# A change to a kernel

A Trainium2 kernel in raw Bass. Each change is traced through the code before it is run; then its result is given, and at the end why.

## The inputs

From the reference program:

~~~python
D_MODEL = 1024
BATCH = 1
SEQ = 512
DEPTH = 2
DEC_BATCH = 8
DEC_SEQ = 4
PAST_LEN = 4096
PAGE_SIZE = 128
HEAD_DIM = 64
SSD_WIDTH = D_MODEL // 2
SSD_HEADS = SSD_WIDTH // HEAD_DIM
SSD_HEAD_DIM = HEAD_DIM
SSD_GROUPS = 2
SSD_STATE = 128
SSD_CONV = 4
SSD_CONV_CH = SSD_WIDTH + 2 * SSD_GROUPS * SSD_STATE
SSD_CHUNK = 128
GLA_WIDTH = D_MODEL // 4
GLA_HEADS = GLA_WIDTH // HEAD_DIM
GLA_DV = HEAD_DIM
GLA_DK = HEAD_DIM // 2
GLA_GATE_RANK = 16
GLA_TAU = 16.0
GLA_CHUNK = 64
MLA_WIDTH = D_MODEL - SSD_WIDTH - GLA_WIDTH
MLA_HEADS = MLA_WIDTH // HEAD_DIM
MLA_NOPE = HEAD_DIM
MLA_ROPE = HEAD_DIM // 2
MLA_DV = HEAD_DIM
MLA_Q_LORA = 192
MLA_KV_LORA = 128
MLA_SCALE = (MLA_NOPE + MLA_ROPE) ** -0.5
ROPE_THETA = 10000.0
Q_BLOCK = 128
D_FF = 2816
FFN_CONV = 3
PLE_DIM = 256
DN_ALPHA = (2 * DEPTH) ** 0.25
DN_BETA = (8 * DEPTH) ** -0.25
IN_COLS = sum(IN_SPLITS)
kernel_name = "hymba_ssd_gla_mla_deepnorm_step"
~~~

The reference program's inputs, by name, type and shape:

~~~text
x_prompt: float32 [1, 512, 1024]
x_sample: float32 [8, 4, 1024]
cache_kv_latent: float32 [2, 320, 128, 128]
cache_k_rope: float32 [2, 320, 128, 32]
state_ssm: float32 [2, 8, 8, 64, 128]
state_ssm_conv: float32 [2, 8, 3, 1024]
state_gla: float32 [2, 8, 4, 32, 64]
state_ffn_conv: float32 [2, 8, 2, 2816]
page_table: int32 [8, 32]
p_prompt: float32 [2, 1, 512, 256]
p_sample: float32 [2, 8, 4, 256]
ln_in_g: float32 [1024]
ln_in_b: float32 [1024]
w_in: float32 [2, 1024, 2680]
ssd_conv_w: float32 [2, 4, 1024]
ssd_conv_b: float32 [2, 1024]
ssd_dt_bias: float32 [2, 8]
ssd_a_log: float32 [2, 8]
ssd_d: float32 [2, 8]
ssd_norm_g: float32 [2, 512]
gla_gate_w: float32 [2, 16, 128]
gla_gate_b: float32 [2, 128]
gla_norm_g: float32 [2, 64]
mla_q_norm_g: float32 [2, 192]
mla_w_uq: float32 [2, 192, 384]
mla_kv_norm_g: float32 [2, 128]
mla_w_uk: float32 [2, 128, 4, 64]
mla_w_uv: float32 [2, 128, 4, 64]
w_out: float32 [2, 1024, 1024]
ln1_g: float32 [2, 1024]
ln1_b: float32 [2, 1024]
ffn_w_up: float32 [2, 1024, 5632]
ffn_conv_w: float32 [2, 3, 2816]
ffn_conv_b: float32 [2, 2816]
ffn_w_down: float32 [2, 2816, 1024]
ple_w_proj: float32 [2, 256, 1024]
ple_w_gate: float32 [2, 1024, 1024]
ln2_g: float32 [2, 1024]
ln2_b: float32 [2, 1024]
~~~

## The kernel

This version passes the check below. Parts that the changes do not touch are left out, as marked.

~~~python
from contextlib import ExitStack
import concourse.bass as bass
from concourse import mybir
F32 = mybir.dt.float32
F32R = mybir.dt.float32r
I32 = mybir.dt.int32
U32 = mybir.dt.uint32
ALU = mybir.AluOpType
ACT = mybir.ActivationFunctionType
AX = mybir.AxisListType
P = 128
D = 1024
SEQ, NSEQ, LDEC = 512, 8, 4
DEPTH = 2
NS = NSEQ * LDEC
T = SEQ + NS
HALF = T // 2
KD = D // P
PT = SEQ // P
TT = PT + 1
# ... lines 21 to 27 left out
SCALE_MLA = (64 + 32) ** -0.5
ALPHA = (2 * DEPTH) ** 0.25
SH, SP_, SN = 8, 64, 128
# ... lines 31 to 38 left out
J_Z, J_Q, J_K, J_V, J_R, J_CQ, J_CKV, J_KR, J_KS, J_MISC = 0, 4, 5, 6, 8, 10, 11, 12, 13, 14
# ... lines 40 to 51 left out
CONST, NCONST = const_layout()
def host_constants():
    import numpy as np
    c = np.zeros((P, NCONST), np.float32)
    def put(name, a):
        lo, hi = CONST[name]
# ... lines 58 to 104 left out
def build(nc, a, o):
    pe, dve, act, pool = nc.tensor, nc.vector, nc.scalar, nc.gpsimd
    ctx = ExitStack()
    with ctx:
# ... lines 109 to 120 left out
        def sem(name):
            s = scopes[1].enter_context(nc.semaphore(name))
            this_stage.append(s)
            return s
# ... lines 125 to 137 left out
        proj = big[:, 0:15 * T].rearrange("p (j t) -> p j t", j=15)
# ... lines 139 to 143 left out
        mixT = sb("mixT", [P, KD, T])
        arena = sb("arena", [P, 2 * (RUN * R + RUN * RD)])
# ... lines 146 to 148 left out
        hst = sb("hst", [P, 512])
# ... lines 150 to 156 left out
        ps = ctx.enter_context(nc.psum_tensor("ps", [P, 8, 512], F32))
# ... lines 158 to 164 left out
        def C(name, rows=P):
            lo, hi = CONST[name]
            return cst[0:rows, lo:hi]
        ident = C("ident")
        sel = C("sel").rearrange("p (h m) -> p h m", h=4)
        def halves(bank, rows=P):
            return ps[0:rows, bank:bank + 2, 0:HALF]
        def two(ap):
            return ap.rearrange("p (h t) -> p h t", h=2)
        def col(k, row):
            return par[:, k, row:row + 1]
        W_CONV, B_CONV, G1, B1, G2, B2, ROW_A, ROW_B = 24, 28, 29, 30, 31, 32, 33, 34
# ... lines 177 to 185 left out
        def store(eng, dst, src):
            eng.dma_start(dst, src).then_inc(stored, 16)
            stores[0] += 16
        def start_load(eng, slot, pieces):
            for dst, src in pieces:
                eng.dma_start(dst, src).then_inc(ring_full[slot], 16)
# ... lines 192 to 251 left out
        def high_x(dst, src, s_high):
            for k in range(KD):
                act.activation(dst[:, k], src[:, k], ACT.Copy).then_inc(s_high, 1)
        def low_x(e, dst, src, high, s_high, s_low):
            for k in range(KD):
                e.wait_ge(s_high, k + 1)
                dve.tensor_tensor(dst[:, k], src[:, k], high[:, k].bitcast(F32), ALU.subtract).then_inc(s_low, 1)
# ... lines 259 to 268 left out
        def layer_norm(tag, gain, bias):
            new_stage()
            s_mean, s_ctr, s_sq, s_var, s_rstd, s_nrm, s_out = (
                sem(f"{tag}_{n}") for n in ("mean", "ctr", "sq", "var", "rstd", "nrm", "out"))
            sq = arena[:, 0:KD * T].rearrange("p (j t) -> p j t", j=KD)
            rstd = arena[:, KD * T:(KD + 1) * T]
            lv = arena[:, (KD + 1) * T:(KD + 2) * T]
            with nc.Block() as block:
# ... lines 277 to 290 left out
                def _(e):
                    e.wait_ge(s_mean, 1)
                    for k in range(KD):
                        dve.tensor_tensor(two(xT[:, k]), two(xT[:, k]), halves(0), ALU.subtract).then_inc(s_ctr, 1)
# ... lines 295 to 300 left out
                def _(e):
                    for k in range(KD):
                        e.wait_ge(s_ctr, k + 1)
                        act.activation(sq[:, k], xT[:, k], ACT.Square).then_inc(s_sq, 1)
                    e.wait_ge(s_var, 1)
                    act.activation(two(lv), halves(2), ACT.Ln, bias=C("eps_ln"))
                    e.drain()
                    act.activation(rstd, lv, ACT.Exp, scale=-0.5).then_inc(s_rstd, 1)
                    for k in range(KD):
                        e.wait_ge(s_nrm, k + 1)
                        act.activation(xT[:, k], xT[:, k], ACT.Identity, bias=bias(k)).then_inc(s_out, 1)
# ... lines 312 to 315 left out
        s_const, s_x, s_pg = sem("const_in"), sem("x_in"), sem("pages_in")
        s_tr, s_ev, s_idx = sem("x_transposed"), sem("x_kept"), sem("idx_ready")
        with nc.Block() as block:
# ... lines 319 to 324 left out
            def _(e):
# ... lines 326 to 335 left out
                e.wait_ge(s_tr, 2 * TT + 1)
                act.activation(lncol, ps[:, 6, 0:16].rearrange("p (k r) -> p k r", k=KD), ACT.Copy).then_inc(s_ev, 1)
                e.wait_ge(s_tr, 2 * TT + 2)
                act.activation(pagef[:, 32:40], ps[0:32, 7, 0:NSEQ], ACT.Copy).then_inc(s_ev, 1)
                e.wait_ge(s_ev, 2 * TT + 2)
            @block.tensor
            def _(e):
# ... lines 343 to 357 left out
                pe.transpose(ps[0:32, 7, 0:NSEQ], pagef[0:NSEQ, 0:32], ident[0:NSEQ, 0:NSEQ]).then_inc(s_tr, 1)
                e.wait_ge(s_ev, 2 * TT + 2)
                pe.matmul(ps[:, 7, 0:NSEQ], C("pgsel", 32), pagef[:, 32:40], start=True, stop=True).then_inc(s_tr, 1)
            @block.vector
            def _(e):
# ... lines 363 to 365 left out
                e.wait_ge(s_tr, 2 * TT + 3)
                dve.tensor_scalar(idx[:, :], ps[:, 7, 0:NSEQ], 4.0, C("quarter"), ALU.mult, ALU.add).then_inc(s_idx, 1)
# ... lines 368 to 376 left out
        dt_, la, cum, etot, wdt, tv, te = (sm(40 + 40 * i) for i in range(7))
# ... lines 378 to 383 left out
        with nc.Fori(0, DEPTH) as L:
            rows_a = mixT[:, :, :].rearrange("p j t -> p (j t)")[0:35, 0:D]
            s_rows, s_ptr, s_pev, s_w = sem("rows_in"), sem("par_transposed"), sem("par_kept"), sem("small_weights_in")
            with nc.Block() as block:
                @block.sync
                def _(e):
                    n = 0
                    for dst, src in [
# ... lines 392 to 407 left out
                        e.dma_start(dst, src, allow_slow_non_contiguous=True).then_inc(s_rows, 16)
# ... lines 409 to 413 left out
                def _(e):
# ... lines 415 to 434 left out
                    e.drain()
# ... lines 436 to 452 left out
            s_kept, s_cnv, s_xc = sem("proj_kept"), sem("conv_done"), sem("conv_silu")
            s_seed, s_rtr, s_rev = sem("conv_seeded"), sem("convrows_transposed"), sem("convrows_kept")
# ... lines 455 to 457 left out
            s_craw = sem("convrows_packed")
            s_wh, s_wl, s_xh, s_xl = (sem(f"in_{n}") for n in ("w_high", "w_low", "x_high", "x_low"))
            crow_s = arena[0:24, 3072:4096]
            with nc.Block() as block:
# ... lines 462 to 494 left out
                def _(e):
# ... lines 496 to 502 left out
                    for i, (t, c0, w, kind, j) in enumerate(PROJ_TILES):
# ... lines 504 to 513 left out
                        else:
                            dst = proj[0:w, j if kind != "z" else J_Z + j]
# ... lines 516 to 524 left out
                    e.drain()
# ... lines 526 to 541 left out
                def _(e):
                    low_x(e, xl_in, xT, xh_in, s_xh, s_xl)
                    dve.memset(F[:, :, 0:3], 0.0).then_inc(s_seed, 1)
                    for k in range(KD):
                        dve.tensor_copy(F[:, k, 3 + SEQ:].rearrange("p (b r) -> p b r", b=NSEQ)[:, :, 0:3],
                                        par[:, k, 0:24].rearrange("p (b r) -> p b r", b=NSEQ)).then_inc(s_seed, 1)
                    e.wait_ge(s_seed, 1 + KD)
                    for k in range(KD):
# ... lines 550 to 553 left out
                        dve.tensor_scalar(ac, F[:, k, 0:FO], col(k, W_CONV), col(k, B_CONV), ALU.mult, ALU.add)
                        for w in range(1, 4):
                            e.drain()
                            last = dve.scalar_tensor_tensor(out=ac, in0=F[:, k, w:w + FO], scalar=col(k, W_CONV + w),
                                                            in1=ac, op0=ALU.mult, op1=ALU.add)
                        last.then_inc(s_cnv, 1)
                    e.wait_ge(s_cnv, KD)
            new_stage()
            n_all = [(c * P, P) for c in range(PT)] + [(SEQ, NS)]
            s_dtt, s_dts, s_dte, s_cum, s_cumk = (sem(f"dt_{n}") for n in ("raw", "step", "exp", "cum", "kept"))
            s_tok, s_xw, s_bt, s_sc, s_ms, s_bc, s_dm, s_ec, s_e, s_se, s_cp, s_y, s_yev, s_u, s_hst = (
                sem(f"ssd_{n}") for n in ("tok", "xw", "bt", "scores", "masked", "cumrow", "diff", "expcum", "decay",
                                          "weighted", "cdecay", "y", "y_kept", "update", "state"))
# ... lines 567 to 579 stand in the diff
            st = Ff[:, 0:4096].rearrange("p (q n) -> p q n", q=32)
            finbuf = arena[:, 9728:10240]
            with nc.Block() as block:
                @block.sync
                def _(e):
                    for b in range(NSEQ):
                        e.dma_start(st[:, 4 * b:4 * b + 4, :],
                                    a["state_ssm"][L, b].rearrange("(g h) p n -> (h p) g n", h=2)).then_inc(s_stin, 16)
                    e.wait_ge(s_fink, 1)
                    store(e, o["ssm_prompt"][L, 0].rearrange("(g h) p n -> (h p) g n", h=2),
                          finbuf.rearrange("p (g n) -> p g n", g=4))
                    e.wait_ge(s_upk, 32)
# ... lines 592 to 594 left out
                def _(e):
                    for j, (t0, n) in enumerate(n_all):
                        last = pe.transpose(ps[0:n, 7, 32 * j:32 * j + 32], proj[M_DT:M_DT + 32, J_MISC, t0:t0 + n],
                                            ident[M_DT:M_DT + 32, M_DT:M_DT + 32])
                    last.then_inc(s_dtt, 1)
                    e.wait_ge(s_dts, 3)
                    la4 = la[:, 0:PT, :].rearrange("p j h -> p (j h)")
                    pe.matmul(ps[:, 7, 160:192], C("tri"), la4, start=True, stop=True)
                    pe.matmul(ps[:, 7, 192:224], C("ones"), la4, start=True, stop=True)
                    pe.matmul(ps[0:NS, 7, 224:232], C("trib", NS), la[0:NS, PT, :], start=True, stop=True)
# ... lines 605 to 611 stand in the diff
                            e.wait_ge(s_bt, c)
                        for k in range(4):
                            pe.transpose(ps[0:n, 0, k * P:(k + 1) * P], xc[:, k, cols], ident)
                        for k in range(2):
                            last = pe.transpose(ps[0:n, 1, k * P:(k + 1) * P], xc[:, 4 + k, cols], ident)
                        last.then_inc(s_tok, 1)
                        if c:
                            e.wait_ge(s_ms, c)
                        for g in range(2):
                            last = pe.matmul(ps[0:n, 2, g * n:(g + 1) * n], xc[:, 4 + g, cols], xc[:, 6 + g, cols],
                                             start=True, stop=True)
                        last.then_inc(s_sc, 1)
                        if c:
                            e.wait_ge(s_dm, c)
                            e.wait_ge(s_ec, c)
                        tri = C("tri") if n == P else C("trib", NS)
                        for h in range(SH):
# ... lines 629 to 634 stand in the diff
                        if c < PT:
# ... lines 636 to 647 stand in the diff
                        e.wait_ge(s_bt, c + 1)
# ... lines 649 to 665 stand in the diff
                            c0 = (h // 2) * NS + b * LDEC
# ... lines 667 to 703 stand in the diff
                    e.wait_ge(s_dtt, 1)
                    raw = ps[:, 7, 0:160].rearrange("p (j h) -> p j h", j=TT)
                    dve.tensor_tensor(tv[:, 0:PT, :], raw[:, 0:PT, 0:8], dtb.unsqueeze(1).to_broadcast([P, PT, 8]),
                                      ALU.add)
                    dve.tensor_tensor(tv[0:NS, PT, :], raw[0:NS, PT, 0:8], dtb[0:NS], ALU.add)
                    e.drain()
                    dve.scalar_tensor_tensor(out=te, in0=tv, scalar=-1.0, in1=tv, op0=ALU.mult, op1=ALU.max
                                             ).then_inc(s_dts, 1)
                    e.wait_ge(s_dte, 1)
                    dve.scalar_tensor_tensor(out=dt_, in0=tv, scalar=0.0, in1=te, op0=ALU.max, op1=ALU.add
                                             ).then_inc(s_dts, 1)
                    e.wait_ge(s_dts, 2)
                    dve.scalar_tensor_tensor(out=la, in0=dt_, scalar=-1.0,
                                             in1=aexp.unsqueeze(1).to_broadcast([P, TT, 8]),
                                             op0=ALU.mult, op1=ALU.mult).then_inc(s_dts, 1)
                    e.wait_ge(s_cum, 1)
                    for j, rows, src in [(slice(0, PT), P, slice(160, 192)), (slice(PT, TT), NS, slice(224, 232))]:
                        w = src.stop - src.start
                        dve.tensor_copy(cum[0:rows, j, :], ps[0:rows, 7, src].rearrange("p (j h) -> p j h", h=8))
                        dve.tensor_copy(etot[0:rows, j, :],
                                        ps[0:rows, 7, src.start + (32 if w == 32 else 8):
                                           src.stop + (32 if w == 32 else 8)].rearrange("p (j h) -> p j h", h=8))
                    e.drain()
                    dve.tensor_tensor(te, etot, cum, ALU.subtract).then_inc(s_cumk, 1)
# ... lines 728 to 747 stand in the diff
                        if c:
                            e.wait_ge(s_e, c)
                        for h in range(SH):
# ... lines 751 to 796 stand in the diff
                    act.activation(te, te, ACT.Exp, scale=-1.0)
                    e.drain()
                    act.activation(te, te, ACT.Ln, bias=1.0).then_inc(s_dte, 1)
                    e.wait_ge(s_cumk, 1)
                    act.activation(te, te, ACT.Exp).then_inc(s_cumk, 1)
                    act.activation(etot, etot, ACT.Exp).then_inc(s_cumk, 1)
# ... lines 803 to 811 stand in the diff
                        for g in range(2):
                            last = act.activation(EC[:, 4 * g:4 * g + 4],
                                                  ps[:, 3 + g, 0:4 * n].rearrange("p (h t) -> p h t", h=4), ACT.Exp)
                        last.then_inc(s_ec, 1)
# ... lines 816 to 854 stand in the diff
            s_lg, s_lu, s_ls, s_le, s_b, s_d, s_ex, s_q = (
                sem(f"gla_{n}") for n in ("logit", "logit_kept", "abs", "softplus", "cumsum", "rest", "exps", "qk"))
            s_gs, s_df, s_ge, s_pk, s_pr, s_at, s_ab, s_vt, s_vk, s_vm, s_gu, s_st, s_o, s_ok = (
                sem(f"glat_{n}") for n in ("state_in", "diff", "decay", "times_k", "times_q", "att", "att_spread",
                                           "tok", "tok_kept", "vmask", "update", "states", "out", "out_kept"))
            s_gq, s_gm, s_gr, s_gn = (sem(f"glan_{n}") for n in ("squared", "sumsq", "rstd", "normed"))
            gl, gb, geb, ged, gqs, gke = (arena[:, i * T:(i + 1) * T] for i in range(6))
            gqm = arena[:, 6 * T:10 * T].rearrange("p (h t) -> p h t", h=4)
            gp = [arena[:, 5440:7488], arena[:, 7488:9536]]
# ... lines 864 to 871 left out
            NCH = SEQ // GC
            b_tok, b_att, b_upd, b_out = (2, 6), (3, 7), (4, 0), (5, 1)
            gtiles = [(j * P, P, GC) for j in range(PT)] + [(SEQ, NS, LDEC)]
            with nc.Block() as block:
# ... lines 876 to 884 left out
                def _(e):
# ... lines 886 to 890 left out
                    def tokens(j):
                        t0, n, cw = gtiles[j]
# ... lines 893 to 896 left out
                        pe.transpose(ps[0:n, b_tok[j % 2], 256:384], gke[:, t0:t0 + n], ident).then_inc(s_vt, 1)
                    tokens(0)
                    for j, (t0, n, cw) in enumerate(gtiles):
                        nch, i2 = n // cw, j % 2
# ... lines 901 to 941 left out
                    sq = arena[:, 5440:5440 + 2 * T].rearrange("p (k t) -> p k t", k=2)
# ... lines 943 to 948 left out
                def _(e):
                    e.wait_ge(s_lg, 1)
                    act.activation(two(gl), halves(0), ACT.Identity, bias=par[:, 5, ROW_A:ROW_A + 1]).then_inc(s_lu, 1)
                    e.wait_ge(s_ls, 1)
                    act.activation(geb, ged, ACT.Exp, scale=-1.0)
                    e.drain()
                    act.activation(ged, geb, ACT.Ln, bias=1.0).then_inc(s_le, 1)
# ... lines 956 to 959 left out
                    act.activation(gat[:, NCH:NCH + NSEQ],
                                   gb[:, SEQ:T].rearrange("p (c i) -> p c i", i=LDEC)[:, :, LDEC - 1],
                                   ACT.Exp).then_inc(s_ex, 1)
                    e.wait_ge(s_d, 1)
                    act.activation(ged, ged, ACT.Exp).then_inc(s_ex, 1)
                    def decays(j):
                        t0, n, cw = gtiles[j]
                        e.wait_ge(s_df, j + 1)
                        act.activation(gp[j % 2][:, 0:n * cw], gp[j % 2][:, 0:n * cw], ACT.Exp).then_inc(s_ge, 1)
                    def tokens(j):
                        n, i2 = gtiles[j][1], j % 2
# ... lines 971 to 973 left out
                        act.activation(gvt[i2][0:n], ps[0:n, b_tok[i2], 0:256], ACT.Copy).then_inc(s_vk, 1)
                        act.activation(gkt[i2][0:n], ps[0:n, b_tok[i2], 256:384], ACT.Copy).then_inc(s_vk, 1)
# ... lines 976 to 989 left out
                    e.wait_ge(s_ok, TT)
                    e.wait_ge(s_at, TT)
                    act.activation(arena[:, 5440:5440 + 2 * T], mixT[:, 4:6, :].rearrange("p j t -> p (j t)"),
                                   ACT.Square).then_inc(s_gq, 1)
                    e.wait_ge(s_gm, 1)
                    rst = arena[:, 7488:7488 + 2 * T].rearrange("p (k t) -> p k t", k=2)
                    for k in range(2):
                        act.activation(two(rst[:, k]), halves(2 * k), ACT.Ln, bias=C("eps_rms"))
                    e.drain()
                    act.activation(rst, rst, ACT.Exp, scale=-0.5).then_inc(s_gr, 1)
                @block.vector
                def _(e):
# ... lines 1002 to 1006 left out
                    e.drain()
                    dve.tensor_scalar(gl, gl, 1.0 / 16.0, None, ALU.mult)
                    e.drain()
                    dve.tensor_tensor_scan(out=gb, data0=C("reset"), data1=gl, initial=0.0, op0=ALU.mult,
                                           op1=ALU.add).then_inc(s_b, 1)
# ... lines 1012 to 1018 left out
                    dve.tensor_scalar(gqs, proj[:, J_Q], 32 ** -0.5, None, ALU.mult).then_inc(s_q, 1)
# ... lines 1020 to 1022 left out
                    e.drain()
# ... lines 1024 to 1028 left out
                    dve.tensor_tensor(gke, proj[:, J_K], ged, ALU.mult).then_inc(s_q, 1)
                    def differences(j):
                        t0, n, cw = gtiles[j]
# ... lines 1032 to 1039 left out
                        e.drain()
                        dve.tensor_scalar(g, g, 0.0, None, ALU.min).then_inc(s_df, 1)
                    def times_queries(j):
                        t0, n, cw = gtiles[j]
# ... lines 1044 to 1049 left out
                    def states(j):
                        e.wait_ge(s_gu, j + 1)
                        u3 = ps[:, b_upd[j % 2], :].rearrange("p (c v) -> p c v", c=8)
                        if j < PT:
                            for c in range(8):
                                g = 8 * j + c
                                e.wait_ge(s_st, 1 + g)
                                dve.scalar_tensor_tensor(out=gS[:, g + 1, :], in0=gS[:, g, :],
                                                         scalar=gat[:, g:g + 1], in1=u3[:, c, :],
                                                         op0=ALU.mult, op1=ALU.add).then_inc(s_st, 1)
                        else:
# ... lines 1061 to 1064 left out
                            dve.tensor_tensor(gSn, gSn, u3, ALU.add).then_inc(s_st, 1)
                    def spread(j):
                        t0, n, cw = gtiles[j]
# ... lines 1068 to 1086 left out
                    rst = arena[:, 7488:7488 + 2 * T].rearrange("p (k t) -> p k t", k=2)
# ... lines 1088 to 1091 left out
                    e.drain()
# ... lines 1093 to 1096 left out
                def _(e):
                    def times_keys(j):
                        t0, n, cw = gtiles[j]
# ... lines 1100 to 1105 left out
                    def values_by_chunk(j):
                        n, i2 = gtiles[j][1], j % 2
# ... lines 1108 to 1111 left out
                        pool.tensor_tensor(gVm[i2][0:n], gvt[i2][0:n].unsqueeze(1).to_broadcast([n, 8, 256]),
                                           cm.unsqueeze(2).to_broadcast([n, 8, 256]), ALU.mult).then_inc(s_vm, 1)
# ... lines 1114 to 1121 left out
            s_mq, s_ms2, s_ml, s_mr, s_mn, s_qp, s_qk, s_kr, s_lq, s_lk, s_rq = (
                sem(f"mla_{n}") for n in ("squared", "sumsq", "ln", "rstd", "normed", "q_prod", "q_kept", "k_rope",
                                          "lat_prod", "lat_kept", "q_rope"))
            s_ct, s_ck, s_s, s_mk, s_mx, s_p, s_pn, s_pt, s_ptk, s_pv, s_ol, s_yo, s_yk = (
                sem(f"mlap_{n}") for n in ("tok", "tok_kept", "scores", "masked", "max", "exp", "probs", "probs_tr",
# ... lines 1127 to 1150 left out
            with nc.Block() as block:
# ... lines 1152 to 1164 left out
                def _(e):
# ... lines 1166 to 1196 left out
                    for j in range(TT):
                        n = P if j < PT else NS
                        dst = ps[0:n, 4, j * P:(j + 1) * P] if j < PT else ps[0:n, 5, 0:P]
# ... lines 1200 to 1241 left out
                def _(e):
# ... lines 1243 to 1264 left out
                    for i, (qt, h) in enumerate(steps):
# ... lines 1266 to 1269 left out
                        act.activation(Pp[:, i % 2, 0:nk], ps[:, i % 2, 0:nk], ACT.Exp, bias=stat[:, i, 1:2],
                                       scale=SCALE_MLA, accum_out=stat[:, i, 2:3]).then_inc(s_p, 1)
# ... lines 1272 to 1343 left out
            with nc.Block() as block:
# ... lines 1345 to 1353 left out
                def _(e):
# ... lines 1355 to 1372 left out
                    def scores(b):
                        sb_ = 4 - 3 * (b % 2)
                        for g in range(9):
# ... lines 1376 to 1391 left out
                            pe.matmul(ps[:, sb_, 64 * g1:64 * g1 + 64], krs[:, b % 2, g1, :],
                                      qbd[:, b].rearrange("p t q -> p (t q)"), start=(g1 == 0), stop=False,
                                      skip_group_check=True)
                            e.wait_ge(s_ttk, n + 1)
                            for q in range(4):
                                t = 4 * g1 + q
                                last = pe.matmul(ps[:, sb_, 16 * t:16 * t + 16], kvT[:, n % 4, q * P:(q + 1) * P],
                                                 qls[:, b].rearrange("p h l -> p (h l)"), start=False, stop=True,
                                                 skip_group_check=True)
# ... lines 1401 to 1491 left out
                def _(e):
# ... lines 1493 to 1519 left out
                    def normed(b):
                        e.wait_ge(s_zp, b + 1)
                        dve.reciprocal(rz, ps[0:16, 7, 0:1])
                        e.drain()
                        dve.tensor_scalar(olq[:, b, :], ps[0:16, 6, 0:R], rz, None, ALU.mult).then_inc(s_yl, 1)
# ... lines 1525 to 1595 left out
            with nc.Block() as block:
# ... lines 1597 to 1613 left out
                def _(e):
                    def transposed_rows():
                        e.wait_ge(s_pin, 32)
                        for j in range(TT):
                            n = P if j < PT else NS
                            for k in range(2):
                                dst = ps[:, k, j * P:j * P + n] if j < PT else ps[:, 2, k * NS:(k + 1) * NS]
# ... lines 1621 to 1947 left out
~~~

## The check

Each version is built for the chip and then run in the instruction-level simulator with its race detector on. The run must end, and the outputs must be finite and agree with the reference within bounds. A version can fail by a data race, a semaphore race, a deadlock, NaN or inf, wrong values, a read of memory that it has not written, or a refusal by the build. The simulator fills memory that was never written with NaN and refuses most reads of bytes that still belong to an earlier tile.

## Change 1, to the kernel above

~~~diff
--- before.py
+++ after.py
@@ -567,13 +567,20 @@
             s_stin, s_sttr, s_stk, s_bm, s_dc, s_dck, s_up, s_upk, s_fin, s_fink = (
                 sem(f"ssds_{n}") for n in ("state_in", "state_tr", "state_kept", "bmask", "dcol", "dcol_kept",
                                            "update", "updated", "final", "final_kept"))
-            s_dx = sem("ssds_decay_spread")
+            s_dx, s_stu = sem("ssds_decay_spread"), sem("ssds_state_used")
             s_zy, s_ysq, s_yms, s_yln, s_yrs, s_yn = (
                 sem(f"ssdn_{n}") for n in ("gated", "squared", "sumsq", "ln", "rstd", "normed"))
-            Xdt, wX, Btok = arena[:, 0:512], arena[:, 512:1024], arena[:, 1024:1280]
+            Xdt, wX, Btok = ([arena[:, lo:lo + w], arena[:, odd:odd + w]] for lo, odd, w in (
+                (0, 6656, 512), (512, 7168, 512), (1024, 7680, 256)))
             mS = arena[:, 1280:1536]
             def a8(lo, n):
                 return arena[:, lo:lo + 8 * n].rearrange("p (h t) -> p h t", h=SH)
+            SE_at, Cp_at = (4608, 7936), (5632, 8960)
+            gsq = arena[:, 3328:3328 + 4 * T].rearrange("p (j t) -> p j t", j=4)
+            grs = arena[:, 2176:2176 + 2 * T].rearrange("p (g t) -> p g t", g=2)
+            parts = [slice(0, SEQ), slice(SEQ, T)]
+            def sums(part, g):
+                return ps[:, (2, 6)[g], :] if part == 0 else ps[:, 7, 64 + g * NS:64 + (g + 1) * NS]
             hTs = arena[:, 6656:7680].rearrange("p (j m) -> p j m", j=2)
             Bm = arena[0:NS, 7680:9728].rearrange("p (b m) -> p b m", b=NSEQ)
             dcol = small[:, 320:352].rearrange("p (h b) -> p h b", h=4)
@@ -605,7 +612,8 @@
                     pe.matmul(ps[0:NS, 7, 232:240], C("blk", NS), la[0:NS, PT, :], start=True, stop=True).then_inc(
                         s_cum, 1)
                     e.wait_ge(s_cumk, 4)
-                    for c, (t0, n) in enumerate(n_all):
+                    def tokens_and_scores(c):
+                        t0, n = n_all[c]
                         cols = slice(t0, t0 + n)
                         if c:
                             e.wait_ge(s_xw, c)
@@ -629,6 +637,11 @@
                             last = pe.matmul(ps[:, 3 + h // 4, (h % 4) * n:(h % 4 + 1) * n],
                                              la[0:n, c, h:h + 1].to_broadcast([n, P]), tri, start=True, stop=True)
                         last.then_inc(s_bc, 1)
+                    tokens_and_scores(0)
+                    for c, (t0, n) in enumerate(n_all):
+                        i2 = c % 2
+                        if c < PT:
+                            tokens_and_scores(c + 1)
                         e.wait_ge(s_xw, c + 1)
                         e.wait_ge(s_se, c + 1)
                         e.wait_ge(s_cp, c + 1)
@@ -636,12 +649,12 @@
                             e.wait_ge(s_hst, c + 1)
                         if c:
                             e.wait_ge(s_yev, c)
-                        SE, Cp = a8(4608, n), a8(5632, n)
+                        SE, Cp = a8(SE_at[i2], n), a8(Cp_at[i2], n)
                         for h in range(SH):
                             q = 64 * (h % 2)
                             dst = ps[q:q + 64, 5, (h // 2) * n:(h // 2 + 1) * n]
-                            last = pe.matmul(dst, Xdt[0:n, 64 * h:64 * h + 64], SE[0:n, h], start=(c < PT or h < 2),
-                                             stop=False, skip_group_check=True)
+                            last = pe.matmul(dst, Xdt[i2][0:n, 64 * h:64 * h + 64], SE[0:n, h],
+                                             start=(c < PT or h < 2), stop=False, skip_group_check=True)
                             if c < PT:
                                 last = pe.matmul(dst, hst[:, 64 * h:64 * h + 64], Cp[:, h], start=False, stop=True,
                                                  skip_group_check=True)
@@ -649,17 +662,47 @@
                         if c < PT:
                             last.then_inc(s_y, 1)
                             for g in range(2):
-                                last = pe.matmul(ps[:, 6, g * 256:(g + 1) * 256], Btok[:, g * P:(g + 1) * P],
-                                                 wX[:, g * 256:(g + 1) * 256], start=True, stop=True)
+                                last = pe.matmul(ps[:, 6, g * 256:(g + 1) * 256], Btok[i2][:, g * P:(g + 1) * P],
+                                                 wX[i2][:, g * 256:(g + 1) * 256], start=True, stop=True)
                             last.then_inc(s_u, 1)
-                    Cp = a8(5632, NS)
-                    e.wait_ge(s_stin, 16 * NSEQ)
-                    for b in range(NSEQ):
+                    e.wait_ge(s_hst, PT + 1)
+                    for k in range(4):
+                        last = pe.transpose(ps[:, 6, k * P:(k + 1) * P], hst[:, k * P:(k + 1) * P], ident)
+                    last.then_inc(s_fin, 1)
+                    e.wait_ge(s_dx, 1)
+                    for g in range(4):
+                        last = pe.matmul(ps[:, 7, 8 * g:8 * g + 8],
+                                         arena[0:NS, 2560 + g * P:2560 + (g + 1) * P],
+                                         C("firstm", NS), start=True, stop=True)
+                    last.then_inc(s_dc, 1)
+                    def states_across(b):
                         if b >= 2:
                             e.wait_ge(s_stk, b - 1)
                         for k in range(4):
                             last = pe.transpose(ps[:, 3 + b % 2, k * P:(k + 1) * P], st[:, 4 * b + k, :], ident)
                         last.then_inc(s_sttr, 1)
+                    def update(i):
+                        bh, g = i // 4, i % 4
+                        if i >= 2:
+                            e.wait_ge(s_upk, 4 * (i - 1))
+                        pe.matmul(ps[:, i % 2, :].rearrange("p (b n) -> p b n", b=4), wX[0][0:NS, g * P:(g + 1) * P],
+                                  Bm[:, 4 * bh:4 * bh + 4, (g // 2) * P:(g // 2 + 1) * P],
+                                  start=True, stop=True).then_inc(s_up, 1)
+                    def sums_of_squares(part):
+                        for g in range(2):
+                            for k in range(2):
+                                last = pe.matmul(sums(part, g), C("ones"), gsq[:, 2 * g + k, parts[part]],
+                                                 start=(k == 0), stop=(k == 1))
+                        last.then_inc(s_yms, 1)
+                    Cp = a8(Cp_at[0], NS)
+                    e.wait_ge(s_stin, 16 * NSEQ)
+                    states_across(0)
+                    e.wait_ge(s_bm, 1)
+                    for b in range(NSEQ):
+                        if b + 1 < NSEQ:
+                            states_across(b + 1)
+                        if b >= 4:
+                            update(b - 4)
                         e.wait_ge(s_stk, b + 1)
                         for h in range(SH):
                             q = 64 * (h % 2)
@@ -667,37 +710,18 @@
                             last = pe.matmul(ps[q:q + 64, 5, c0:c0 + LDEC],
                                              hTs[:, b % 2, 64 * h:64 * h + 64], Cp[:, h, b * LDEC:(b + 1) * LDEC],
                                              start=False, stop=True, skip_group_check=True)
-                    last.then_inc(s_y, 1)
-                    e.wait_ge(s_hst, PT + 1)
-                    for k in range(4):
-                        last = pe.transpose(ps[:, 0, k * P:(k + 1) * P], hst[:, k * P:(k + 1) * P], ident)
-                    last.then_inc(s_fin, 1)
-                    e.wait_ge(s_dx, 1)
-                    for g in range(4):
-                        last = pe.matmul(ps[:, 7, 8 * g:8 * g + 8],
-                                         arena[0:NS, 2560 + g * P:2560 + (g + 1) * P],
-                                         C("firstm", NS), start=True, stop=True)
-                    last.then_inc(s_dc, 1)
-                    e.wait_ge(s_bm, 1)
-                    for i in range(8):
-                        g, bh = i // 2, i % 2
-                        if i < 2:
-                            e.wait_ge(s_stk, NSEQ)
-                        else:
-                            e.wait_ge(s_upk, 4 * (i - 1))
-                        pe.matmul(ps[:, 3 + i % 2, :].rearrange("p (b n) -> p b n", b=4),
-                                  wX[0:NS, g * P:(g + 1) * P],
-                                  Bm[:, 4 * bh:4 * bh + 4, (g // 2) * P:(g // 2 + 1) * P],
-                                  start=True, stop=True).then_inc(s_up, 1)
-                    sq = arena[:, 0:4 * T].rearrange("p (j t) -> p j t", j=4)
-                    e.wait_ge(s_ysq, 1)
-                    for g in range(2):
-                        for h in range(2):
-                            for k in range(2):
-                                last = pe.matmul(ps[:, 2 * g + h, 0:HALF], C("ones"),
-                                                 sq[:, 2 * g + k, h * HALF:(h + 1) * HALF],
-                                                 start=(k == 0), stop=(k == 1))
-                    last.then_inc(s_yms, 1)
+                        last.then_inc(s_stu if b < NSEQ - 1 else s_y, 1)
+                        if b == 3:
+                            e.wait_ge(s_fink, 1)
+                            e.wait_ge(s_ysq, 1)
+                            sums_of_squares(0)
+                    update(4)
+                    update(5)
+                    e.wait_ge(s_dck, 1)
+                    e.wait_ge(s_ysq, 2)
+                    sums_of_squares(1)
+                    update(6)
+                    update(7)
                 @block.vector
                 def _(e):
                     dve.memset(hst[:, :], 0.0).then_inc(s_hst, 1)
@@ -728,20 +752,23 @@
                     e.wait_ge(s_cumk, 3)
                     dve.tensor_tensor(wdt, te, dt_, ALU.mult).then_inc(s_cumk, 1)
                     e.wait_ge(s_cumk, 4)
-                    for c, (t0, n) in enumerate(n_all):
-                        cols = slice(t0, t0 + n)
-                        dm, E, SE = a8(1536, n), a8(2560, n), a8(4608, n)
+                    def weighted_tokens(c):
+                        t0, n = n_all[c]
+                        i2 = c % 2
+                        dm = a8(1536, n)
                         e.wait_ge(s_tok, c + 1)
-                        if c:
-                            e.wait_ge(s_u, c)
+                        if c >= 2:
+                            e.wait_ge(s_u, c - 1)
                         x3 = ps[0:n, 0, :].rearrange("p (h d) -> p h d", h=SH)
-                        for dst, w in ((Xdt, dt_), (wX, wdt)):
+                        for dst, w in ((Xdt[i2], dt_), (wX[i2], wdt)):
                             last = dve.tensor_tensor(dst[0:n].rearrange("p (h d) -> p h d", h=SH), x3,
                                                      w[0:n, c, :].unsqueeze(2).to_broadcast([n, SH, 64]), ALU.mult)
                         last.then_inc(s_xw, 1)
                         e.wait_ge(s_sc, c + 1)
                         mask = (C("tri") if n == P else C("trib", NS)).unsqueeze(1).to_broadcast([n, 2, n])
                         m3 = mS[0:n, 0:2 * n].rearrange("p (g t) -> p g t", g=2)
+                        if c:
+                            e.wait_ge(s_se, c)
                         dve.tensor_tensor(m3, ps[0:n, 2, 0:2 * n].rearrange("p (g t) -> p g t", g=2), mask, ALU.mult
                                           ).then_inc(s_ms, 1)
                         e.wait_ge(s_bc, c + 1)
@@ -751,46 +778,72 @@
                             last = dve.tensor_scalar(dm[0:n, h], ps[0:n, 3 + h // 4, (h % 4) * n:(h % 4 + 1) * n],
                                                      cum[0:n, c, h:h + 1], 0.0, ALU.subtract, ALU.min)
                         last.then_inc(s_dm, 1)
+                    def decayed_scores(c):
+                        n = n_all[c][1]
+                        E, SE = a8(2560, n), a8(SE_at[c % 2], n)
+                        m3 = mS[0:n, 0:2 * n].rearrange("p (g t) -> p g t", g=2)
                         e.wait_ge(s_e, c + 1)
                         e.wait_ge(s_ms, c + 1)
+                        if c >= 2:
+                            e.wait_ge(s_y, c - 1)
                         for g in range(2):
                             last = dve.tensor_tensor(SE[0:n, 4 * g:4 * g + 4], E[0:n, 4 * g:4 * g + 4],
                                                      m3[:, g].unsqueeze(1).to_broadcast([n, 4, n]), ALU.mult)
                         last.then_inc(s_se, 1)
+                    def output(c):
+                        t0, n = n_all[c]
+                        cols = slice(t0, t0 + n)
                         e.wait_ge(s_y, c + 1)
                         for k in range(4):
                             last = dve.scalar_tensor_tensor(out=mixT[:, k, cols], in0=xc[:, k, cols],
                                                             scalar=col(k, ROW_B), in1=ps[:, 5, k * n:(k + 1) * n],
                                                             op0=ALU.mult, op1=ALU.add)
                         last.then_inc(s_yev, 1)
-                        if c < PT:
-                            h3 = hst[:, :].rearrange("p (h d) -> p h d", h=SH)
-                            dve.tensor_tensor(h3, h3, etot[:, c, :].unsqueeze(2).to_broadcast([P, SH, 64]), ALU.mult)
-                            e.wait_ge(s_u, c + 1)
-                            e.drain()
-                            dve.tensor_tensor(hst[:, :], hst[:, :], ps[:, 6, :], ALU.add).then_inc(s_hst, 1)
+                    def gated(part):
+                        e.wait_ge(s_yev, (PT, TT)[part])
+                        dve.tensor_tensor(mixT[:, 0:4, parts[part]], mixT[:, 0:4, parts[part]],
+                                          proj[:, J_Z:J_Z + 4, parts[part]], ALU.mult).then_inc(s_zy, 1)
+                    def normed(part):
+                        e.wait_ge(s_yrs, part + 1)
+                        for k in range(4):
+                            dve.scalar_tensor_tensor(out=mixT[:, k, parts[part]], in0=mixT[:, k, parts[part]],
+                                                     scalar=col(k, ROW_A), in1=grs[:, k // 2, parts[part]],
+                                                     op0=ALU.mult, op1=ALU.mult).then_inc(s_yn, 1)
+                    h3 = hst[:, :].rearrange("p (h d) -> p h d", h=SH)
+                    weighted_tokens(0)
+                    decayed_scores(0)
+                    for c in range(PT):
+                        weighted_tokens(c + 1)
+                        output(c)
+                        dve.tensor_tensor(h3, h3, etot[:, c, :].unsqueeze(2).to_broadcast([P, SH, 64]), ALU.mult)
+                        e.wait_ge(s_u, c + 1)
+                        e.drain()
+                        dve.tensor_tensor(hst[:, :], hst[:, :], ps[:, 6, :], ALU.add).then_inc(s_hst, 1)
+                        decayed_scores(c + 1)
+                    e.wait_ge(s_se, TT)
                     dve.tensor_copy(arena[0:NS, 2560:3072].rearrange("p (h d) -> p h d", h=SH),
                                     etot[0:NS, PT, :].unsqueeze(2).to_broadcast([NS, SH, 64])).then_inc(s_dx, 1)
+                    gated(0)
                     e.wait_ge(s_dck, 1)
-                    for i in range(8):
-                        g, bh = i // 2, i % 2
+                    def updated(i):
+                        bh, g = i // 4, i % 4
                         e.wait_ge(s_up, i + 1)
+                        if i % 4 == 0:
+                            e.wait_ge(s_sttr, 4 * (bh + 1))
                         for q in range(4):
                             b = 4 * bh + q
                             dve.scalar_tensor_tensor(out=st[:, 4 * b + g, :], in0=st[:, 4 * b + g, :],
-                                                     scalar=dcol[:, g, b:b + 1],
-                                                     in1=ps[:, 3 + i % 2, q * P:(q + 1) * P],
+                                                     scalar=dcol[:, g, b:b + 1], in1=ps[:, i % 2, q * P:(q + 1) * P],
                                                      op0=ALU.mult, op1=ALU.add).then_inc(s_upk, 1)
-                    e.wait_ge(s_yev, TT)
-                    dve.tensor_tensor(mixT[:, 0:4, :], mixT[:, 0:4, :], proj[:, J_Z:J_Z + 4, :], ALU.mult
-                                      ).then_inc(s_zy, 1)
-                    e.wait_ge(s_yrs, 1)
-                    rst = arena[:, 4 * T:6 * T].rearrange("p (g t) -> p g t", g=2)
-                    for k in range(4):
-                        dve.scalar_tensor_tensor(out=mixT[:, k, :], in0=mixT[:, k, :], scalar=col(k, ROW_A),
-                                                 in1=rst[:, k // 2, :], op0=ALU.mult, op1=ALU.mult
-                                                 ).then_inc(s_yn, 1)
-                    e.wait_ge(s_yn, 4)
+                    for i in range(4):
+                        updated(i)
+                    output(PT)
+                    gated(1)
+                    normed(0)
+                    for i in range(4, 8):
+                        updated(i)
+                    normed(1)
+                    e.wait_ge(s_yn, 8)
                 @block.scalar
                 def _(e):
                     e.wait_ge(s_dts, 1)
@@ -803,9 +856,9 @@
                     for c, (t0, n) in enumerate(n_all):
                         dm, E, EC = a8(1536, n), a8(2560, n), a8(3584, n)
                         e.wait_ge(s_tok, c + 1)
-                        if c:
-                            e.wait_ge(s_u, c)
-                        act.activation(Btok[0:n], ps[0:n, 1, 0:256], ACT.Copy).then_inc(s_bt, 1)
+                        if c >= 2:
+                            e.wait_ge(s_u, c - 1)
+                        act.activation(Btok[c % 2][0:n], ps[0:n, 1, 0:256], ACT.Copy).then_inc(s_bt, 1)
                         e.wait_ge(s_dm, c + 1)
                         if c:
                             e.wait_ge(s_cp, c)
@@ -816,39 +869,49 @@
                         if c:
                             e.wait_ge(s_se, c)
                         act.activation(E[0:n], dm[0:n], ACT.Exp).then_inc(s_e, 1)
-                    for b in range(NSEQ):
-                        e.wait_ge(s_sttr, b + 1)
-                        act.activation(hTs[:, b % 2, :], ps[:, 3 + b % 2, :], ACT.Copy).then_inc(s_stk, 1)
                     e.wait_ge(s_fin, 1)
-                    act.activation(finbuf, ps[:, 0, :], ACT.Copy
-                                   ).then_inc(s_fink, 1)
+                    act.activation(finbuf, ps[:, 6, :], ACT.Copy).then_inc(s_fink, 1)
                     e.wait_ge(s_dc, 1)
                     act.activation(dcol, ps[:, 7, 0:32].rearrange("p (g b) -> p g b", g=4), ACT.Copy
                                    ).then_inc(s_dck, 1)
-                    e.wait_ge(s_zy, 1)
-                    e.wait_ge(s_up, 8)
-                    sq = arena[:, 0:4 * T]
-                    act.activation(sq, mixT[:, 0:4, :].rearrange("p j t -> p (j t)"), ACT.Square).then_inc(s_ysq, 1)
-                    e.wait_ge(s_yms, 1)
-                    rst = arena[:, 4 * T:6 * T].rearrange("p (g t) -> p g t", g=2)
-                    for g in range(2):
-                        act.activation(two(rst[:, g, :]), halves(2 * g), ACT.Ln, bias=C("eps_rms"), scale=1.0 / 256)
-                    e.drain()
-                    act.activation(rst, rst, ACT.Exp, scale=-0.5).then_inc(s_yrs, 1)
+                    def squares(part):
+                        e.wait_ge(s_zy, part + 1)
+                        act.activation(gsq[:, :, parts[part]], mixT[:, 0:4, parts[part]], ACT.Square
+                                       ).then_inc(s_ysq, 1)
+                    def factors(part):
+                        e.wait_ge(s_yms, part + 1)
+                        for g in range(2):
+                            act.activation(grs[:, g, parts[part]], sums(part, g), ACT.Ln, bias=C("eps_rms"),
+                                           scale=1.0 / 256)
+                        e.drain()
+                        act.activation(grs[:, :, parts[part]], grs[:, :, parts[part]], ACT.Exp, scale=-0.5
+                                       ).then_inc(s_yrs, 1)
+                    for b in range(NSEQ):
+                        e.wait_ge(s_sttr, b + 1)
+                        if b >= 2:
+                            e.wait_ge(s_stu, b - 1)
+                        act.activation(hTs[:, b % 2, :], ps[:, 3 + b % 2, :], ACT.Copy).then_inc(s_stk, 1)
+                        if b == 0:
+                            squares(0)
+                        if b == 6:
+                            factors(0)
+                    squares(1)
+                    factors(1)
                 @block.gpsimd
                 def _(e):
                     for c, (t0, n) in enumerate(n_all):
-                        EC, Cp = a8(3584, n), a8(5632, n)
+                        EC, Cp = a8(3584, n), a8(Cp_at[c % 2], n)
                         e.wait_ge(s_ec, c + 1)
-                        if c:
-                            e.wait_ge(s_y, c)
+                        if c >= 2:
+                            e.wait_ge(s_y, c - 1)
                         for g in range(2):
                             last = pool.tensor_tensor(Cp[:, 4 * g:4 * g + 4], EC[:, 4 * g:4 * g + 4],
                                                       xc[:, 6 + g, t0:t0 + n].unsqueeze(1).to_broadcast([P, 4, n]),
                                                       ALU.mult)
                         last.then_inc(s_cp, 1)
                     e.wait_ge(s_bt, TT)
-                    pool.tensor_tensor(Bm, Btok[0:NS].unsqueeze(1).to_broadcast([NS, NSEQ, 256]),
+                    e.wait_ge(s_u, PT)
+                    pool.tensor_tensor(Bm, Btok[0][0:NS].unsqueeze(1).to_broadcast([NS, NSEQ, 256]),
                                        C("seqm", NS).unsqueeze(2).to_broadcast([NS, NSEQ, 256]), ALU.mult
                                        ).then_inc(s_bm, 1)
             new_stage()
~~~

### Trace

1. Hunks in order.
- Names: `s_stu`; `Xdt/wX/Btok` doubled (odd copies 6656:7168, 7168:7680, 7680:7936); `SE_at` (4608, 7936), `Cp_at` (5632, 8960); `gsq` 3328:5504, `grs` 2176:3264; `sums` in banks 2, 6 and bank 7 columns 64:128.
- PE: `tokens_and_scores(c+1)` runs before y(c); final transposes move to bank 6; `update` moves to banks 0/1; the sample loop is interleaved with updates and sums.
- DVE: split into `weighted_tokens`, `decayed_scores`, `output`, `gated`, `normed`, `updated`; `s_u` wait loosened to c-1.
- ACT: `Btok[c % 2]`; `finbuf` and `dcol` copies move first; `s_stu` wait; `squares`, `factors`.
- Pool: `Cp_at[c % 2]`, `s_y` wait c-1, `s_u >= PT` before `Bm`.

2. Is the chunk pipeline deadlock free? n is 128 for c=0..3 and 32 for c=4. PE `tokens_and_scores(c+1)` needs xw, bt, ms, dm, ec at c+1, all produced for chunk c. DVE `weighted_tokens(c+1)` needs tok c+2, u >= c, se >= c+1, e >= c+1, and `decayed_scores(c)` precedes it. ACT chunk c+1 needs u >= c, dm c+2, cp c+1 and se c+1. y(c) needs hst c+1 and yev c, both set in DVE trip c-1. No cycle appears for c=0, 2 or 4.

3. Are the double buffers guarded? `Xdt[i2]`/`wX[i2]` for chunk c wait `s_u >= c-1`. That increment sits on the last u matmul of chunk c-2. The Trainium skill, page "TensorE: Matmul & The Clock Gate", states that matmuls finish in program order, so y(c-2) is covered too. `SE` and `Cp` wait `s_y >= c-1`. `m3` now waits `s_se >= c`. Bank 5 waits yev c, and bank 6 waits hst c+1. All close.

4. Do the new arena regions overlap live data? Odd `Cp` is 8960:9984 and `finbuf` is 9728:10240. The `finbuf` write waits `s_fin`, which follows y(3), and PE waited cp >= 4 before y(3). `Bm` (7680:9728) overlaps odd `Btok`, `SE` and `Cp`; `e.wait_ge(s_u, PT)` orders it after their last reader. `hTs` (6656:7680) covers odd `Xdt/wX`; its first copy waits `s_sttr`, after u(3). At n=32, `SE` is 4608:4864, `Cp` 5632:5888, `EC` 3584:3840. `gsq` covers `EC` and `SE` but stops at 5504, short of `Cp`.

5. `squares(0)` writes `gsq` after hTs(0). hTs(0) waits sttr >= 1, from `states_across(0)`, issued after y(4), which waited se and cp >= 5 and read `SE`. That orders the overwrite of `EC` and `SE`. `grs` covers 2560:3072, read by the `s_dc` matmuls; `factors(0)` waits `s_yms`, a later PE increment. Both close.

6. Bank 6: the final transposes wait hst 5, `sums_of_squares(0)` waits `s_fink`, and `factors(0)` waits yms 1. Bank 2 was last read by m3(4), behind ms, se and PE's se wait. Bank 7: `sums_of_squares(1)` waits `s_dck`, and columns 64:128 miss `dcol`'s 0:32. In banks 0/1, update(0) follows PE's xw >= 5 wait; ACT's read of bank 1 is covered by bt 5, then bm. Bank 5 takes no other `start=True` during sample accumulation.

7. Tail counts. `s_y` reaches 5 at b=7, and `s_stu` counts b=0..6. hTs(b) waits stu >= b-1, the readers of the same half. The DVE order `output(PT)`, `gated(1)`, `normed(0)`, `updated(4..7)` meets PE's update(4), update(5), ysq 2, update(6) with upk >= 20. `squares(1)` needs zy 2, set before `updated(4)`. No cycle. `updated(0)` waits sttr >= 4 before it overwrites `st` for b=0..3, and `updated(4)` waits for 8.

8. Can the `s_upk` waits be met by different increments? PE waits 4(i-1), all increments come from DVE, and the sync wait of 32 is unchanged. Trainium skill, page "PSUM — Partial Sum Buffer": the ScalarE and VectorE queues are strict FIFO. No ambiguity follows.

9. New neighbours on ACT. The line `activation(E[0:n], dm[0:n], Exp)` for c=4 is followed by `finbuf` and `dcol`, which touch disjoint bytes. In `factors`, a drain separates Ln from Exp. `factors(1)` writes columns 512:544 of `grs`, disjoint from part 0. `gsq` part 0 writes over `EC`, an earlier ACT write, ordered by ec, cp, PE, sttr as in step 5. `grs` begins at 2176, inside the n=128 `dm`, last read by E(3), long behind se waits.

10. New neighbours on DVE. `weighted_tokens(c+1)` rewrites `dm` after `s_e >= c+1`. `decayed_scores(c+1)` waits ms c+2. The `h3` scaling of `hst` follows `output(c)`, which waited y c+1 (the PE reader). Its previous writer, the hst add of trip c-1, is covered since PE waited hst c+1 before y(c). The copy to 2560:3072 overwrites `E` and waits `s_se >= TT`. `gated(0)` waits yev 4. `normed(0)` waits yrs 1, which chains through yms, ysq and zy. `updated(i)` and `normed` touch disjoint tiles.

11. Does the change of shape at c=4 expose anything? `E` for c=4 waits se >= 4. `EC` for c=4 waits cp >= 4. `Cp[0]` for c=4 waits y >= 3, its chunk 2 reader. Banks 3/4: `states_across(0)` and `states_across(1)` overwrite the cumrow of chunk 4, read by DVE dm(4) and ACT EC(4). PE waited se >= 5, behind e 5 and dm 5, and cp >= 5, behind ec 5. Closed.

12. Bank collisions between readers. DVE dm(c) reads banks 3/4 and ACT EC(c) waits dm c+1 first. Bank 0 is read by DVE and bank 1 by ACT in the chunk loop; later only DVE reads them. ACT's `factors(0)` reads banks 2 and 6 while PE writes 0, 1, 5; the next PE write to bank 2 or 6 lies beyond the stage. DVE `output(PT)` reads bank 5 after y 5, the last PE write there. Bank 7's earlier DVE read of `cum` is behind cumk 4.

13. Values. `update(i)` and `updated(i)` both use bh = i//4, g = i%4 and bank i%2. Chunk 4 is even, so `wX[0]`, `Btok[0]` and `Cp_at[0]` are its data, and nothing overwrites 512:1024 now that the squares have moved. `sums(0, g)` is 512 columns, one bank. In bank 7 the g=0 group finishes before the g=1 `start`, which clears bits but keeps data. `squares(0)` reads `mixT` prompt columns while `output(PT)` writes 512:544. `Bm` occupies partitions 0:32 and ends where `finbuf` begins. The arena size is left out, but 9984 is below `finbuf`'s end at 10240.

14. Weighing. No race, cycle or index error was found in the printed lines. The riskiest new access is `squares(0)` writing `gsq` over the sample chunk's `EC` and `SE`. It is closed by `e.wait_ge(s_sttr, b + 1)` at b=0, behind PE's `s_se` and `s_cp` waits for c=4. The forecast is a pass.

Verdict before the run: it passes the check (chance of passing: 77 in 100).

### Result

The version passed the check.

## Why change 1 passed

A near version failed with a data race:

~~~text
RaceCondition: Single-core race (core 0)
WRITE(arena) without proper synchronization with prior op READ(arena) which is DVE instruction #169, but this WRITE is only synchronized with DVE instructions through #167.
Prior Instruction I-2713 : DVE TensorTensor wait:S[ssd_y]>=3 out=[dt.float32@arena_set+4608:[[10240, 32], [1, 128]]] in=[dt.float32@arena_set+2560:[[10240, 32], [1, 128]], dt.float32@arena_set+1280:[[10240, 32], [0, 4], [1, 32]]] op=AluOpType.mult 
Current Instruction I-2715 : DVE TensorCopy out=[dt.float32@arena_set+2560:[[10240, 32], [1, 512]]] in=[dt.float32@small_set+192:[[400, 32], [1, 8], [0, 64]]]  update:S[ssds_decay_spread]++1
~~~

From that version to this one:

~~~diff
--- before.py
+++ after.py
@@ -821,4 +821,5 @@
                         dve.tensor_tensor(hst[:, :], hst[:, :], ps[:, 6, :], ALU.add).then_inc(s_hst, 1)
                         decayed_scores(c + 1)
+                    e.wait_ge(s_se, TT)
                     dve.tensor_copy(arena[0:NS, 2560:3072].rearrange("p (h d) -> p h d", h=SH),
                                     etot[0:NS, PT, :].unsqueeze(2).to_broadcast([NS, SH, 64])).then_inc(s_dx, 1)
~~~

The easiest place to break was the DVE queue at the end of the chunk loop. The last `decayed_scores(c + 1)` handles the sample chunk and reads `E = a8(2560, n)`; at n = 32 that is columns 2560:2816 on 32 partitions, and the g = 0 multiply reads 2560:2688. The next DVE instruction, the `tensor_copy` of `etot`, writes `arena[0:NS, 2560:3072]` over those bytes.

`e.wait_ge(s_se, TT)` closes it. `s_se` rises once per chunk, on the g = 1 multiply, so TT = 5 is reached only when the sample chunk's multiplies complete.

The near version lacks that line. Its message names I-2713, which waits `ssd_y >= 3` (c - 1 at c = 4), writes offset 4608 and reads offset 2560, and I-2715, the copy to offset 2560, synchronized only through DVE #167 while the read is #169.

The rule comes from the message, for two compute instructions on DVE: an overwrite must be ordered behind an earlier read by a covering wait or an explicit drain, even though both are on the same engine. The Trainium skill, page "VectorE: DVE Perf Modes", measures a same-engine read-after-write hazard; it does not state this write-after-read case, so harm on a chip is not run.

In the original kernel the sample chunk's `e.wait_ge(s_y, c + 1)` stood before the copy, and PE raised `s_y` only after waiting `s_se >= 5`. The change moved `output(PT)` after the copy.

The trace in hindsight. The forecast was right. Step 10 decided it: "The copy to 2560:3072 overwrites `E` and waits `s_se >= TT`", the line the near version lacks. Step 14 ranked `squares(0)` as riskiest instead.

Step 4's "`gsq` covers `EC` and `SE`" is true as written, for the n = 32 `SE` at 4608:4864 that it names: 3328:5504 covers only the even copy at 4608, not the odd one at 7936; the sample chunk uses the even one, so step 5 stands.

Step 8 leaned on FIFO issue order for `s_upk`; the pass settles that for the simulator only. Steps 2 and 12 rested on printed waits. Step 12's list of banks that PE writes during `factors(0)` is short: no wait orders `states_across(7)`, which writes bank 4, against `factors(0)`. Bank 4 is neither 2 nor 6, so the conclusion stands. Step 13 noted the arena size as left out; the message shows a row of 10240.

To carry over. When a reordering makes an overwrite directly follow a read of the same bytes on one engine, check which wait used to stand between them and whether it moved; here the write needed a wait that covers the read, such as one on the reader's own semaphore at its final count, or an explicit drain.
